# A change to a kernel

A Trainium2 kernel in raw Bass for eight cores. Each change is traced through the code before it is run; then its result is given, and at the end why.

## The inputs

From the reference program:

~~~python
D_MODEL = 1024
BATCH = 8
SEQ = 2048
DEPTH = 2
GRID_W = 64
CTX_LEN = 256
EPS = 1e-6
A_HEADS = 4
A_HEAD_DIM = 64
A_WIDTH = 2 * A_HEADS * A_HEAD_DIM
ROPE_THETA = 10000.0
ATTN_Q_BLOCK = 128
B_HEADS = 4
B_KEY_DIM = 128
B_VAL_DIM = 128
B_KEY_TOT = B_HEADS * B_KEY_DIM
B_WIDTH = B_HEADS * B_VAL_DIM
HGRN_CHUNK = 64
C_GROUPS = 4
C_GROUP_DIM = 128
C_WIDTH = C_GROUPS * C_GROUP_DIM
C_CHUNK = 128
D_WIDTH = 512
CONV_W = 3
EVEN_SPLITS = (A_WIDTH, A_WIDTH, A_WIDTH, A_WIDTH, B_KEY_TOT, B_WIDTH, B_KEY_TOT, B_KEY_TOT, B_WIDTH)
ODD_SPLITS = (C_WIDTH, C_WIDTH, C_WIDTH, D_WIDTH, D_WIDTH, D_WIDTH, D_WIDTH)
EVEN_IN = sum(EVEN_SPLITS)
ODD_IN = sum(ODD_SPLITS)
N_EVEN = (DEPTH + 1) // 2
N_ODD = DEPTH // 2
def setup_inputs(seed: int = 0) -> dict:
    key = jax.random.key(seed)
    ks = jax.random.split(key, 20)
    nrm = lambda k, shape, s: jax.random.normal(k, shape, jnp.float32) * s
    return {
        "x": nrm(ks[0], (BATCH, SEQ, D_MODEL), 1.0),
        "c": nrm(ks[1], (BATCH, D_MODEL), 1.0),
        "ctx": nrm(ks[2], (BATCH, CTX_LEN, D_MODEL), 1.0),
        "c_ctx": nrm(ks[3], (D_MODEL,), 1.0),
        "norm_gain": 1.0 + nrm(ks[4], (DEPTH, D_MODEL), 0.02),
        "ada_w": nrm(ks[5], (DEPTH, D_MODEL, 3 * D_MODEL), D_MODEL ** -0.5),
        "ada_b": nrm(ks[6], (DEPTH, 3 * D_MODEL), 0.02),
        "even_w_in": nrm(ks[7], (N_EVEN, D_MODEL, EVEN_IN), D_MODEL ** -0.5),
        "even_w_out": nrm(ks[8], (N_EVEN, A_WIDTH + B_WIDTH, D_MODEL), (A_WIDTH + B_WIDTH) ** -0.5),
        "attn_qk_gain": 1.0 + nrm(ks[9], (N_EVEN, 2, A_HEAD_DIM), 0.02),
        "attn_lambda": nrm(ks[10], (N_EVEN, 4, A_HEAD_DIM), 0.1),
        "attn_subln_gain": 1.0 + nrm(ks[11], (N_EVEN, 2 * A_HEAD_DIM), 0.02),
        "hgrn_lb_logits": nrm(ks[12], (2, N_EVEN + 1, B_KEY_TOT), 0.5),
        "hgrn_norm_gain": 1.0 + nrm(ks[13], (N_EVEN, B_VAL_DIM), 0.02),
        "odd_w_in": nrm(ks[14], (N_ODD, D_MODEL, ODD_IN), D_MODEL ** -0.5),
        "odd_w_out": nrm(ks[15], (N_ODD, C_WIDTH + D_WIDTH, D_MODEL), (C_WIDTH + D_WIDTH) ** -0.5),
        "gmlp_v_gain": 1.0 + nrm(ks[16], (N_ODD, C_WIDTH), 0.02),
        "gmlp_w_s": nrm(ks[17], (N_ODD, C_GROUPS, C_CHUNK, C_CHUNK), C_CHUNK ** -0.5),
        "gmlp_b_s": 1.0 + nrm(ks[18], (N_ODD, C_GROUPS, C_CHUNK), 0.02),
        "conv_w": nrm(ks[19], (N_ODD, CONV_W, D_WIDTH), CONV_W ** -0.5),
    }
~~~

## The kernel

This version passes the check below. Parts that the changes do not touch are left out, as marked.

~~~python
import numpy as np
import concourse.bass as bass
import concourse.mybir as mybir
from concourse.bass_utils import run_bass_kernel_spmd
from concourse.alu_op_type import AluOpType as ALU
F32 = mybir.dt.float32
BF16 = mybir.dt.bfloat16
AF = mybir.ActivationFunctionType
AX = mybir.AxisListType
D = 1024
SEQ = 2048
CTX = 256
NT = SEQ + CTX
EPS = 1e-6
LAM_INIT = 0.8 - 0.6 * 1.0
ENGINES = ("pe", "act", "dve", "pool", "sp")
class Waits:
    def __init__(self, engine):
        self.engine = engine
        self.reached = {}
    def wait_ge(self, sem, value):
        if value > self.reached.get(sem.name, 0):
            self.reached[sem.name] = value
            self.engine.wait_ge(sem, value)
    def at(self, instruction, sem, value):
        if value > self.reached.get(sem.name, 0):
            self.reached[sem.name] = value
            instruction._wait_ge(sem, value)
        return instruction
class Use:
    def __init__(self, bank, full, before, after):
        self.bank = bank
        self.full = full
        self.before = before
        self.after = after
# ... lines 36 to 38 left out
        self.through = [0] * 8
        self.turn = 0
    def take(self, bank, readers=1):
        before = self.through[bank]
# ... lines 43 to 46 left out
        bank = banks[self.turn % len(banks)]
# ... lines 48 to 52 left out
        self.top = 0
# ... lines 54 to 62 left out
    def f32(self, *shape):
        n = int(np.prod(shape))
        off = self.top
        self.top += n
        assert self.top <= self.n, ("arena overflow", self.top, self.n)
        return self.view(self.ap[:, off:off + n], shape)
    def bf16(self, *shape):
        n = int(np.prod(shape))
        nw = (n + 1) // 2
        off = self.top
        self.top += nw
        assert self.top <= self.n, ("arena overflow", self.top, self.n)
        return self.view(self.ap[:, off:off + nw].bitcast(BF16)[:, 0:n], shape)
# ... lines 76 to 78 left out
    engine, w = k.eng[e], k.w[e]
# ... lines 80 to 84 left out
ADA_FIRST = (2, 3, 0, 1)
ADA_LATER = ((0, 4), (0, 5), (1, 0), (1, 1), (1, 2), (1, 3), (1, 4), (1, 5))
def load_ada(k, out, l, n, sem):
    k.pool.dma_start(out=out, in_=k.adaw_d[l].rearrange("(k p) n -> p k n", p=128)[:, :, n * 512:(n + 1) * 512]).then_inc(sem, 16)
# ... lines 89 to 95 stand in the diff
            sp.dma_start(out=k.cs, in_=k.cs_d).then_inc(s["adab"], 16)
def pool_ada(k):
    pool, s = k.pool, k.s
    for i, n in enumerate(ADA_FIRST):
        load_ada(k, k.wada[i], 0, n, s["wada%d" % i])
    for g in (1, 2, 0, 3):
        pool.dma_start(out=k.wA[g], in_=k.ewA_d.rearrange("(k p) n -> p k n", p=128)[:, :, g * 512:(g + 1) * 512]).then_inc(s["wA%d" % g], 16)
    pool.memset(k.mh, -0.5)
    pool.memset(k.vaug[:, :, :, 128:130], 1.0)
def act_ada(k):
# ... lines 106 to 122 stand in the diff
    w.wait_ge(s["adab"], 32)
    for p in range(2):
        for half in range(2):
            to, of = slice(32 * half, 32 * half + 32), slice(64 * p + 32 * (1 - half), 64 * p + 32 * (1 - half) + 32)
            g_to = k.gqk[:, 64 * p + 32 * half:64 * p + 32 * half + 32].unsqueeze(1).to_broadcast([128, 16, 32])
            g_of = k.gqk[:, of].unsqueeze(1).to_broadcast([128, 16, 32])
            dve.tensor_tensor(out=k.tabC[:, :, p, to], in0=k.cs[:, :, 0:32], in1=g_to, op=ALU.mult)
            dve.scalar_tensor_tensor(out=k.tabS[:, :, p, to], in0=k.cs[:, :, 32:64], scalar=1.0 if half else -1.0, in1=g_of, op0=ALU.mult, op1=ALU.mult).then_inc(s["tab"], 1)
    dve.tensor_scalar(out=k.gS, in0=k.gS, scalar1=1.0 - LAM_INIT, scalar2=None, op0=ALU.mult)
    dve.tensor_tensor(out=k.lamb[:, 0:64], in0=k.lamb[:, 0:64], in1=k.lamb[:, 64:128], op=ALU.mult)
    dve.tensor_tensor(out=k.lamb[:, 128:192], in0=k.lamb[:, 128:192], in1=k.lamb[:, 192:256], op=ALU.mult).then_inc(s["lam"], 1)
# ... lines 134 to 164 stand in the diff
def with_q(t):
    return max(0, t - 1)
def qss_before(t):
    return 2 * t + max(0, t - 2)
def act_square_x(k, t):
    act, w, s = k.act, k.w["act"], k.s
    w.wait_ge(s["nsq"], t)
    sq = act.activation(out=k.junk, in_=k.xt[t % 3], func=AF.Square, accum_out=k.ssx[:, t:t + 1])
    w.at(sq, s["xt%d" % (t % 3)], 16 * (t // 3 + 1))
    sq.then_inc(s["nsq"], 1)
def sp_proj(k):
    sp, w, s = k.sp, k.w["sp"], k.s
# ... lines 177 to 187 stand in the diff
            w.wait_ge(s["hT"], t)
            w.wait_ge(s["xb"], t + 1)
            for c in range(8):
                mm = pe.transpose(out=pt[:, c, :], in_=k.xb[t % 2][:, c * 128:(c + 1) * 128], identity=k.identB)
            mm.then_inc(s["tr"], 1)
        if 0 <= step - 1 < N_TOK:
            t = step - 1
            lhs = k.hT[:, :, t * 128:(t + 1) * 128]
            b = 2 * (t % 2)
            w.wait_ge(s["hT"], t + 1)
            w.wait_ge(s["qk_read"], t - 1)
# ... lines 199 to 205 left out
            mm.then_inc(s["qk"], 1)
            w.wait_ge(s["wA2"], 16)
            w.wait_ge(s["v_out"], t)
# ... lines 209 to 211 left out
            if t >= 2:
                w.wait_ge(s["wA3"], 16)
                w.wait_ge(s["g_out"], t - 2)
# ... lines 215 to 231 stand in the diff
            ev.then_inc(s["hT"], 1)
        if step + 2 < N_TOK:
            act_square_x(k, step + 2)
        if 0 <= step - 1 < N_TOK:
            t = step - 1
            b, lo = 2 * (t % 2), 0 if t >= 2 else 512
            w.wait_ge(s["qss"], qss_before(t - 1) + 1 if t else 0)
            sq = act.activation(out=k.sq[:, lo:1024], in_=k.psum[:, b:b + 2, :].rearrange("p b n -> p (b n)")[:, lo:1024], func=AF.Square)
            w.at(sq, s["qk"], t + 1)
            sq.then_inc(s["sqk"], 1)
            ev = act.copy(out=k.vaug[:, t, :, 0:128], in_=k.bank(4).rearrange("p (h n) -> p h n", n=128))
            w.at(ev, s["v"], t + 1)
            ev.then_inc(s["v_out"], 1)
            if t >= 2:
# ... lines 246 to 261 stand in the diff
            w.wait_ge(s["qk_read"], t + 1)
            w.wait_ge(s["rope_add"], with_q(t))
            w.wait_ge(s["qss"], qss_before(t + 1))
            w.wait_ge(s["qktr"], t - 1)
            f = dve.tensor_tensor(out=k.qkb[t % 2][:, 64 * lo:1024].rearrange("p (g n) -> p g n", n=64), in0=k.qc[t % 2][:, 64 * lo:1024].rearrange("p (g n) -> p g n", n=64),
# ... lines 267 to 305 stand in the diff
        if 0 <= step + 1 < N_TOK:
            t = step + 1
            r = 1 if t < 2 else 0
            w.wait_ge(s["tr"], t - 1)
            w.wait_ge(s["nmod"], t + 1)
            pool.tensor_tensor(out=k.xb[t % 2], in0=k.xt[t % 3], in1=k.bc[r][:, 0:D], op=ALU.add).then_inc(s["xb"], 1)
        if step + 2 < N_TOK:
            t = step + 2
            w.wait_ge(s["nsq"], t + 1)
            pool.tensor_scalar(out=k.ssx[:, t:t + 1], in0=k.ssx[:, t:t + 1], scalar1=1.0 / D, scalar2=EPS, op0=ALU.mult, op1=ALU.add).then_inc(s["nrs"], 1)
            w.wait_ge(s["nrs"], 2 * t + 1)
            pool.tensor_tensor(out=k.rsx[:, t:t + 1], in0=k.ssx[:, t:t + 1], in1=k.mh[:, 0:1], op=ALU.pow).then_inc(s["nrs"], 1)
# ... lines 318 to 329 stand in the diff
def acc_bank(m, t):
    return (m * 4 + t) // 3
def acc_of(k, m, t):
    c = ((m * 4 + t) % 3) * 130
    return k.psum[:, acc_bank(m, t), c:c + 130]
# ... lines 335 to 338 left out
def sp_attn(k):
    sp, w, s = k.sp, k.w["sp"], k.s
    w.wait_ge(s["qkT"], N_TOK)
    sp.dma_start(out=k.grow2[0:1, :], in_=k.ng_d[1:2, :]).then_inc(s["grow2"], 16)
    for n, (l, c) in enumerate(ADA_LATER):
        w.wait_ge(s["row2"], later_rows(n - 1))
        sp.dma_start(out=k.bias2[n % 2][0:1, :], in_=k.adab_d[l:l + 1, c * 512:(c + 1) * 512]).then_inc(s["bias%d" % (n % 2)], 16)
        if n >= 1:
            w.wait_ge(s["row2"], later_rows(n))
            sp.dma_start(out=k.mods_d[0:1, (n - 1) * 512:n * 512], in_=k.row2[(n - 1) % 2][0:1, :]).then_inc(s["mods%d" % ((n - 1) % 2)], 16)
    w.wait_ge(s["row2"], later_rows(8))
    sp.dma_start(out=k.mods_d[0:1, 7 * 512:8 * 512], in_=k.row2[1][0:1, :]).then_inc(s["mods1"], 16)
    for p in range(2):
        w.wait_ge(s["mods%d" % p], 64)
    sp.dma_start(out=k.gate_bc[0], in_=k.mods_d[0, 0:D].partition_broadcast(128)).then_inc(s["gate_bc"], 16)
# ... lines 354 to 359 stand in the diff
        mm = pe.matmul(k.bank(3 + 2 * (g % 2) + m), lhsT=k.qkT[rows, 4 + b // 4, j * 128:(j + 1) * 128], rhs=k.qkT[rows, b // 4, q0:q0 + 512], start=True, stop=True)
        w.at(mm, s["exp"], g - 1)
    mm.then_inc(s["score"], 1)
def pe_yt(k, b):
    pe, w, s = k.pe, k.w["pe"], k.s
    pyt = k.bank_bf(7)[:, 0:512].rearrange("p (t c) -> p t c", c=128)
    n = later_chunk(b + 1)
    if n is not None:
        w.wait_ge(s["row2"], later_rows(n + 1))
    w.wait_ge(s["yT"], b)
    w.wait_ge(s["ep_y"], 5 * (b + 1))
    for t in range(4):
        mm = pe.transpose(out=pyt[:, t, :], in_=k.ep_y[:, (b % 2) * 4 + t, :], identity=k.identB)
# ... lines 373 to 385 stand in the diff
                first = (m * 4 + t) % 3 == 0
                if j == 0 and b > 0 and (m, t) == (1, 2):
                    pe_score(k, g + 3)
                mm = pe.matmul(acc_of(k, m, t)[:, 0:129], lhsT=k.Et[g % 3][:, m * 512 + t * 128:m * 512 + (t + 1) * 128], rhs=k.vaug[:, j, b // 4, 0:129],
                               start=(j == 0 and first), stop=(j == N_KEYS - 1), skip_group_check=True)
                if j == 0 and first and b > 0:
                    w.at(mm, s["acc"], 3 * (b - 1) + acc_bank(m, t) + 1)
        mm.then_inc(s["pv"], 1)
        n = later_chunk(b)
        if n is not None and j < 8:
# ... lines 396 to 398 left out
            mm = pe.matmul(k.bank(7)[0:1, :], lhsT=k.csT[:, j, 0:1], rhs=k.wa2[n % 2][:, j, :], start=(j == 0), stop=(j == 7))
            if j == 7:
                mm.then_inc(s["ada_mm"], 1)
        if b > 0 and j == 13:
            pe_yt(k, b - 1)
def act_attn(k):
    act, w, s = k.act, k.w["act"], k.s
    w.wait_ge(s["lam"], 2)
    act.activation(out=k.lamt[:, 2:4], in_=k.lamt[:, 0:2], func=AF.Exp).then_inc(s["lam_exp"], 1)
    for g in range(N_UNITS):
        w.wait_ge(s["pv"], g - 2)
# ... lines 410 to 415 stand in the diff
    dve.scalar_tensor_tensor(out=k.lamt[:, 4:5], in0=k.lamt[:, 3:4], scalar=-LAM_INIT, in1=k.lamt[:, 2:3], op0=ALU.add, op1=ALU.subtract).then_inc(s["lam"], 1)
    for b in range(N_BLOCKS):
        h, i = divmod(b, 4)
        acc = k.accS.rearrange("p (a c) -> p a c", c=130)
        w.wait_ge(s["pv"], N_KEYS * (b + 1))
        for bank, n in ((0, 390), (1, 390), (2, 260)):
# ... lines 422 to 424 left out
        dve.reciprocal(out=es[:, 0:8].unsqueeze(2), in_=acc[:, :, 128:129]).then_inc(s["ep"], 1)
# ... lines 426 to 433 left out
        for t in range(4):
            sl = (b % 2) * 4 + t
            w.wait_ge(s["ep"], 19 * b + 3 + t)
            dve.scalar_tensor_tensor(out=k.ep_f[:, 2 * sl + 1, :], in0=acc[:, t, 0:128], scalar=es[:, t:t + 1], in1=k.ep_f[:, 2 * sl, :], op0=ALU.mult, op1=ALU.add).then_inc(s["ep"], 1)
# ... lines 438 to 443 left out
        dve.tensor_scalar(out=es[:, 8:12], in0=es[:, 8:12], scalar1=1.0 / 128, scalar2=EPS, op0=ALU.mult, op1=ALU.add).then_inc(s["ep"], 1)
# ... lines 445 to 447 left out
            dve.scalar_tensor_tensor(out=k.ep_f[:, 2 * sl, :], in0=k.ep_f[:, 2 * sl + 1, :], scalar=es[:, 12 + t:13 + t], in1=k.gS, op0=ALU.mult, op1=ALU.mult).then_inc(s["ep"], 1)
        n = later_chunk(b + 1)
        if n is not None:
# ... lines 451 to 457 stand in the diff
                w.wait_ge(s["grow2"], 16)
                w.wait_ge(s["row2"], later_rows(n) + 1)
                add = dve.scalar_tensor_tensor(out=row, in0=row, scalar=1.0, in1=k.grow2[0:1, (c - 2) * 512:(c - 1) * 512], op0=ALU.add, op1=ALU.mult)
            add.then_inc(s["row2"], 1)
        w.wait_ge(s["ytr"], b + 1)
        dve.tensor_copy(out=k.yT[:, h, i * 512:(i + 1) * 512], in_=k.bank_bf(7)[:, 0:512]).then_inc(s["yT"], 1)
def pool_attn(k):
    pool, w, s = k.pool, k.w["pool"], k.s
    w.wait_ge(s["qkT"], N_TOK)
    for n in range(2):
        load_ada(k, k.wa2[n], ADA_LATER[n][0], ADA_LATER[n][1], s["wa2%d" % n])
    load_wvg(k)
# ... lines 470 to 476 stand in the diff
        pool.tensor_tensor(out=es[:, 12:16], in0=es[:, 8:12], in1=k.mh[:, 0:4], op=ALU.pow).then_inc(s["ep_y"], 1)
        w.wait_ge(s["ytr"], b - 1)
        for t in range(4):
# ... lines 480 to 543 left out
class HgrnUses:
# ... lines 545 to 548 left out
    def step(self, what, a, i):
# ... lines 550 to 578 left out
def sp_hgrn_consts(k):
    sp, w, s = k.sp, k.w["sp"], k.s
    w.wait_ge(s["score"], 8 * N_KEYS)
    for d in range(2):
        for e in range(2):
            sp.dma_start(out=k.lbl[:, d, e, :], in_=k.lbl_d[d, e].rearrange("(h p) -> p h", p=128), allow_slow_non_contiguous=True).then_inc(s["lbl"], 16)
    sp.dma_start(out=k.tri, in_=k.tri_d).then_inc(s["bconst"], 16)
    sp.dma_start(out=k.smask, in_=k.smask_d).then_inc(s["bconst"], 16)
    sp.dma_start(out=k.hgT, in_=k.hg_d.rearrange("(p o) -> p o", o=1), allow_slow_non_contiguous=True).then_inc(s["bconst"], 16)
def pe_hgrn(k):
# ... lines 589 to 592 left out
    for what, a, i in hgrn_order():
# ... lines 594 to 651 left out
        elif what == "U":
# ... lines 653 to 659 left out
            for d in range(2):
                c0 = block_tokens(pair_blocks(p)[d])[0] // 64
                for n, c in enumerate(group_chunks(i, d)):
                    half = c % 2
                    rows = slice(64 * half, 64 * half + 64)
# ... lines 665 to 693 left out
def act_hgrn(k):
# ... lines 695 to 699 left out
    for what, a, i in hgrn_order():
# ... lines 701 to 703 left out
        if what == "v":
            u = of["v", 0, i]
            w.wait_ge(s["full%d" % u.bank], u.full)
            act.copy(out=k.vtok[:, i, :], in_=k.bank(u.bank)).then_inc(s["free%d" % u.bank], 1)
# ... lines 708 to 711 left out
        elif what == "T":
# ... lines 713 to 719 left out
            act.copy(out=kt[:, :, 0:nt // 128, :], in_=pk[:, :, 0:nt // 128, :]).then_inc(s["free%d" % u.bank], 1)
# ... lines 721 to 745 left out
        elif what == "E":
            w.wait_ge(s["marg"], a + 1)
            for d in range(2):
                b = pair_blocks(p)[d]
                c0 = block_tokens(b)[0] // 64
                lo, hi = (0, nt // 64) if p else ((1, 4) if d == 0 else (0, 3))
# ... lines 752 to 754 left out
                act.activation(out=k.m[d][:, c0 + lo:c0 + hi], in_=k.marg[par][:, d, lo:hi], func=AF.Exp).then_inc(s["m"], 1)
# ... lines 756 to 762 left out
        elif what == "q":
            for d in range(2):
# ... lines 765 to 768 left out
                act.copy(out=k.qf[:, (b - 1) * 512:b * 512], in_=k.bank(u.bank)).then_inc(s["free%d" % u.bank], 1)
# ... lines 770 to 782 left out
def dve_hgrn(k):
# ... lines 784 to 790 left out
    dve.tensor_scalar(out=k.lbv[:, 0, :, :], in0=k.lbv[:, 0, :, :], scalar1=1.0, scalar2=None, op0=ALU.add).then_inc(s["lb_add"], 1)
# ... lines 792 to 795 left out
    dve.tensor_scalar(out=k.lbv[:, 2, :, :], in0=k.lbv[:, 0, :, :], scalar1=-1.0, scalar2=None, op0=ALU.add).then_inc(s["lbv"], 1)
    w.wait_ge(s["lbv"], 1)
    for what, a, i in hgrn_order():
# ... lines 799 to 803 left out
        if what == "mid":
# ... lines 805 to 816 left out
            dve.tensor_tensor(out=k.lall[:, 0:nch].unsqueeze(2), in0=G3[1][:, :, 63:64], in1=lfb[:, :, 63:64], op=ALU.add).then_inc(s["mid1"], 1)
            w.wait_ge(s["mid1"], a + 1)
            lo = 0 if p else 1
            dve.tensor_tensor(out=marg[:, 0, lo:nch].unsqueeze(2), in0=G3[0][:, lo:nch, 31:32], in1=k.lstb[0][:, cf + lo - 1:cf + nch - 1].unsqueeze(2), op=ALU.add)
            dve.tensor_tensor(out=k.lall[:, 8:8 + nch].unsqueeze(2), in0=k.lall[:, 0:nch].unsqueeze(2), in1=G3[1][:, :, 31:32], op=ALU.subtract).then_inc(s["mid2"], 1)
# ... lines 822 to 958 left out
def sp_wo0(k):
    sp, w, s = k.sp, k.w["sp"], k.s
# ... lines 961 to 964 left out
        sp.dma_start(out=k.o_stg[c % 3], in_=k.ewout_d[c * 128:(c + 1) * 128, :]).then_inc(s["wos%d" % (c % 3)], 16)
def sp_tail(k):
    sp, w, s = k.sp, k.w["sp"], k.s
# ... lines 968 to 973 left out
        sp.dma_start(out=k.o_xt[t], in_=k.x_d[t * 128:(t + 1) * 128, :]).then_inc(s["oxt%d" % t], 16)
    sp.dma_start(out=k.gate_bc[1], in_=k.mods_d[0, 3 * D:4 * D].partition_broadcast(128)).then_inc(s["gate_bc"], 16)
    sp.dma_start(out=k.bc1, in_=k.mods_d[0, D:3 * D].partition_broadcast(128)).then_inc(s["bc1"], 16)
    sp.dma_start(out=k.wsF, in_=k.ws_d.rearrange("g t s -> t g s")).then_inc(s["cconst"], 16)
    sp.dma_start(out=k.bsT, in_=k.bs_d.rearrange("g t -> t g"), allow_slow_non_contiguous=True).then_inc(s["cconst"], 16)
    sp.dma_start(out=k.vgS, in_=k.vg_d.partition_broadcast(128)).then_inc(s["cconst"], 16)
    for t in range(3):
        sp.dma_start(out=k.cwT[:, :, t], in_=k.cw_d[t].rearrange("(j p) -> p j", p=128), allow_slow_non_contiguous=True).then_inc(s["cw"], 16)
    for t in range(N_TILES):
        for u in us.o[t]:
            w.wait_ge(s["free%d" % u.bank], u.after)
        if t + 2 < N_TILES:
            sp.dma_start(out=k.o_xt[t % 2], in_=k.x_d[(t + 2) * 128:(t + 3) * 128, :]).then_inc(s["oxt%d" % (t % 2)], 16)
        sp.dma_start(out=k.out_d[t * 128:(t + 1) * 128, :], in_=k.xnew[t % 3]).then_inc(s["xst%d" % (t % 3)], 16)
    for c in range(8):
# ... lines 989 to 992 left out
        sp.dma_start(out=k.o_stg[c % 3], in_=k.owout_d[c * 128:(c + 1) * 128, :]).then_inc(s["wos%d" % (c % 3)], 16)
# ... lines 994 to 996 left out
    for i in range(4):
        sp.dma_start(out=k.xr[i], in_=k.out_d[i * 128:(i + 1) * 128, :]).then_inc(s["xr%d" % i], 16)
    for i in range(N_TILES):
        for u in uc.out[i]:
            w.wait_ge(s["free%d" % u.bank], u.after)
        sp.dma_start(out=k.out_d[i * 128:(i + 1) * 128, :], in_=k.xr[i % 4]).then_inc(s["store%d" % (i % 4)], 16)
        if i >= 1 and i + 3 < N_TILES:
            w.wait_ge(s["store%d" % ((i - 1) % 4)], 16 * ((i - 1) // 4 + 1))
            sp.dma_start(out=k.xr[(i - 1) % 4], in_=k.out_d[(i + 3) * 128:(i + 4) * 128, :]).then_inc(s["xr%d" % ((i - 1) % 4)], 16)
    for p in range(4):
        w.wait_ge(s["store%d" % p], 64)
def pe_tail(k):
# ... lines 1009 to 1011 left out
    for t in range(N_TILES + 3):
# ... lines 1013 to 1055 left out
        if 0 <= t - 1 < N_TILES:
            i, u = t - 1, us.t[t - 1]
            pt = k.bank_bf(u.bank).rearrange("p (j c) -> p j c", c=128)
# ... lines 1059 to 1063 left out
def act_tail(k):
# ... lines 1065 to 1067 left out
    for t in range(N_TILES + 3):
        if 0 <= t - 2 < N_TILES:
            i, u = t - 2, us.t[t - 2]
            pt = k.bank_bf(u.bank).rearrange("p (j c) -> p j c", c=128)
            ev = act.copy(out=k.h1[:, :, i * 128:(i + 1) * 128], in_=pt)
            w.at(ev, s["full%d" % u.bank], u.full)
            ev.then_inc(s["free%d" % u.bank], 1)
        if t < N_TILES:
            w.wait_ge(s["free%d" % us.o[t][0].bank], us.o[t][0].after)
            sq = act.activation(out=k.xm[t % 2], in_=k.xnew[t % 3], func=AF.Square, accum_out=k.t_stat[:, 0, t:t + 1])
            w.at(sq, s["free%d" % us.o[t][1].bank], us.o[t][1].after)
            sq.then_inc(s["t_sum"], 1)
        if 0 <= t - 2 < N_TILES:
# ... lines 1081 to 1084 left out
            ev = act.activation(out=k.c_gu[p], in_=k.bank(us.u[i].bank), func=AF.Gelu)
            w.at(ev, s["full%d" % us.u[i].bank], us.u[i].full)
            ev.then_inc(s["free%d" % us.u[i].bank], 1)
            w.wait_ge(s["c_vn"], i - 1)
            ev = act.activation(out=k.c_gv[p], in_=k.bank(us.v[i].bank), func=AF.Gelu)
            w.at(ev, s["full%d" % us.v[i].bank], us.v[i].full)
            ev.then_inc(s["free%d" % us.v[i].bank], 1)
            w.wait_ge(s["c_u"], i - 1)
            ev = act.activation(out=k.c_sg[p], in_=k.bank(us.g[i].bank), func=AF.Tanh, scale=0.5)
            w.at(ev, s["full%d" % us.g[i].bank], us.g[i].full)
            ev.then_inc(s["free%d" % us.g[i].bank], 1)
        if 0 <= t - 3:
            i, u = t - 3, us.y[t - 3]
            ev = act.copy(out=k.yT[:, 0:4, i * 128:(i + 1) * 128], in_=k.bank_bf(u.bank)[:, 0:512].rearrange("p (g c) -> p g c", c=128))
            w.at(ev, s["full%d" % u.bank], u.full)
            ev.then_inc(s["free%d" % u.bank], 1)
def dve_tail(k):
    dve, w, s = k.dve, k.w["dve"], k.s
    us = TailUses(k.bk["dve"])
    for t in range(N_TILES + 3):
        if t < N_TILES:
            for n in range(2):
# ... lines 1107 to 1112 left out
                dve.tensor_tensor(out=k.xnew[t % 3][:, n * 512:(n + 1) * 512], in0=k.bank(u.bank), in1=k.o_xt[t % 2][:, n * 512:(n + 1) * 512], op=ALU.add).then_inc(s["free%d" % u.bank], 1)
# ... lines 1114 to 1116 left out
        if 0 <= t - 3:
# ... lines 1118 to 1123 left out
            for g in range(4):
                ev = dve.scalar_tensor_tensor(out=k.c_y[i % 2][:, g * 128:(g + 1) * 128], in0=ps[:, g, :], scalar=k.bsT[:, g:g + 1], in1=k.c_gu[i % 2][:, g * 128:(g + 1) * 128], op0=ALU.add, op1=ALU.mult)
            ev.then_inc(s["free%d" % u.bank], 1)
# ... lines 1127 to 1131 left out
        if 0 <= t - 2 < N_TILES:
# ... lines 1133 to 1140 left out
            dve.tensor_scalar(out=k.c_st[:, i, 1:2], in0=k.c_st[:, i, 0:1], scalar1=1.0 / 512, scalar2=EPS, op0=ALU.mult, op1=ALU.add).then_inc(s["c_ms"], 1)
            w.wait_ge(s["free%d" % u.bank], u.after - 1)
            dve.scalar_tensor_tensor(out=sg, in0=sg, scalar=1.0, in1=k.bank(u.bank), op0=ALU.add, op1=ALU.mult).then_inc(s["free%d" % u.bank], 1)
            w.wait_ge(s["c_rs"], i + 1)
            dve.scalar_tensor_tensor(out=k.c_vn[i % 2], in0=gv, scalar=k.c_st[:, i, 2:3], in1=k.vgS, op0=ALU.mult, op1=ALU.mult).then_inc(s["c_vn"], 1)
def pool_tail(k):
# ... lines 1147 to 1152 left out
    for t in range(N_TILES + 2):
        if t < N_TILES:
            w.wait_ge(s["t_sum"], t + 1)
            pool.tensor_scalar(out=k.t_stat[:, 1, t:t + 1], in0=k.t_stat[:, 0, t:t + 1], scalar1=1.0 / D, scalar2=EPS, op0=ALU.mult, op1=ALU.add).then_inc(s["t_ms"], 1)
            w.wait_ge(s["t_ms"], t + 1)
            pool.tensor_tensor(out=k.t_stat[:, 2, t:t + 1], in0=k.t_stat[:, 1, t:t + 1], in1=k.mhalf, op=ALU.pow).then_inc(s["t_rstd"], 1)
# ... lines 1159 to 1161 left out
            pool.tensor_tensor(out=k.xm[t % 2], in0=k.xs[t % 2], in1=k.bc1[:, 0:D], op=ALU.add).then_inc(s["xm"], 1)
# ... lines 1163 to 1166 left out
        if 0 <= t - 2:
            i = t - 2
            w.wait_ge(s["c_ms"], i + 1)
            pool.tensor_tensor(out=k.c_st[:, i, 2:3], in0=k.c_st[:, i, 1:2], in1=k.mhalf, op=ALU.pow).then_inc(s["c_rs"], 1)
# ... lines 1171 to 1208 left out
def act_conv(k):
# ... lines 1210 to 1212 left out
    for n in range(17):
        if n < 16:
# ... lines 1215 to 1217 left out
            ev = act.copy(out=k.d_csb[n % 2], in_=k.bank(u.bank))
            w.at(ev, s["full%d" % u.bank], u.full)
            ev.then_inc(s["free%d" % u.bank], 1)
# ... lines 1221 to 1225 left out
        if n < 16:
# ... lines 1227 to 1229 left out
            ev = act.activation(out=k.d_sgd[n % 2], in_=k.bank(u.bank), func=AF.Silu)
            w.at(ev, s["full%d" % u.bank], u.full)
            ev.then_inc(s["free%d" % u.bank], 1)
def dve_conv(k):
# ... lines 1234 to 1236 left out
    for n in range(17):
# ... lines 1238 to 1244 left out
        if n >= 1:
            m = n - 1
            w.wait_ge(s["conv0"], m + 1)
            dve.scalar_tensor_tensor(out=k.cvt[m % 4], in0=zcols(k, m, 1), scalar=k.cwT[:, m // 4, 1:2], in1=k.cvt[m % 4], op0=ALU.mult, op1=ALU.add).then_inc(s["conv1"], 1)
# ... lines 1249 to 1254 left out
        if n >= 1:
# ... lines 1256 to 1258 left out
            dve.scalar_tensor_tensor(out=k.cvt[m % 4], in0=zcols(k, m, 2), scalar=k.cwT[:, m // 4, 2:3], in1=k.cvt[m % 4], op0=ALU.mult, op1=ALU.add).then_inc(s["conv2"], 1)
# ... lines 1260 to 1264 left out
    for i in range(N_TILES):
        for n in range(2):
# ... lines 1267 to 1270 left out
            dve.tensor_tensor(out=xr, in0=k.bank(u.bank), in1=xr, op=ALU.add).then_inc(s["free%d" % u.bank], 1)
# ... lines 1272 to 1292 left out
def lay_out(k, nc):
    NW = (nc.sbuf_bytes_remaining - 2048) // 4
    AR = Arena(nc.alloc_sbuf_tensor("arena", [128, NW], F32).ap())
    k.hT = AR.bf16(8, NT)
# ... lines 1297 to 1299 left out
    k.identF, k.cvT, k.gqk, k.lamb, k.gS = AR.f32(128), AR.f32(8, 2), AR.f32(128), AR.f32(256), AR.f32(128)
    PACK = AR.top - PK
    AR.top = PK
    k.pack = AR.f32(PACK)
    k.identB = AR.bf16(128)
# ... lines 1305 to 1307 left out
    AR.top = GB + D
    k.lbl, k.tri, k.smask, k.hgT = AR.f32(2, 2, 4), AR.f32(2, 128), AR.f32(512), AR.f32(1)
    assert AR.top <= P_TOP
    AR.top = P_TOP
    k.wA = [AR.bf16(8, 512) for _ in range(4)]
    QK = AR.top
    k.qkT = AR.bf16(8, NT)
    k.vaug = AR.bf16(18, 4, 130)
    GA = AR.top
    k.gateA = AR.bf16(16, 512)
    k.lamt, k.mh = AR.f32(8), AR.f32(16)
    k.csT = AR.bf16(8, 2)
    T = AR.top
    k.ssx, k.rsx = AR.f32(18), AR.f32(18)
    k.qss, k.qrs = [AR.f32(16) for _ in range(2)], [AR.f32(16) for _ in range(2)]
    T1 = AR.top
# ... lines 1324 to 1334 stand in the diff
    AR.top = GB
    k.bc[0] = AR.f32(2 * D)
    AR.top = GA + 2 * D
    k.bc[1] = AR.f32(2 * D)
    AR.top = YT
    k.tabC, k.tabS = AR.f32(16, 2, 64), AR.f32(16, 2, 64)
    k.xt, k.xb = [AR.f32(D) for _ in range(3)], [AR.bf16(D) for _ in range(2)]
    assert AR.top <= YT + 4 * SEQ
    AR.top = T
    k.Et = [AR.bf16(1024) for _ in range(3)]
    k.accS, k.ep_f, k.ep_y = AR.f32(8 * 130), AR.f32(16, 128), AR.bf16(8, 128)
    k.ep_s = [AR.f32(16) for _ in range(2)]
    AR.top = YT + 2 * SEQ
    k.grow2, k.bias2, k.row2 = AR.f32(D), [AR.f32(512) for _ in range(2)], [AR.f32(512) for _ in range(2)]
    AR.top = P_TOP + 4 * D
    k.wa2 = [AR.bf16(8, 512) for _ in range(2)]
    assert AR.top <= QK
    AR.top = P_TOP
    k.Smid = [AR.bf16(32, 128) for _ in range(2)]
    AR.top = P_TOP
# ... lines 1355 to 1377 left out
    AR.top = 0
# ... lines 1379 to 1381 left out
    AR.top = 0
    wD23 = [AR.bf16(4, 8, 128) for _ in range(2)]
    AR.top = P_TOP
# ... lines 1385 to 1390 left out
    AR.top = XT
    k.wD = [wD0, AR.bf16(4, 8, 128)] + wD23
    AR.top = WB
    k.o_wo = [AR.bf16(D) for _ in range(6)]
    Z = AR.top
    AR.top = HG_TOP
    k.o_wo += [AR.bf16(D) for _ in range(2)]
    AR.top = Z
# ... lines 1399 to 1415 left out
    AR.top = Z
# ... lines 1417 to 1453 left out
def sp_program(k):
# ... lines 1455 to 1458 left out
    stage_end(k, "sp")
    sp_wo0(k)
    sp_tail(k)
def build(debug=False):
    nc = bass.Bass("TRN2", target_bir_lowering=False)
    k = Kernel()
    def din(name, shape, dt=F32):
        return nc.dram_tensor(name, list(shape), dt, kind="ExternalInput").ap()
# ... lines 1467 to 1473 stand in the diff
    k.ewA_d = din("even_w_A", [D, 2048])
    k.ewB_d = din("even_w_B", [4, 128, 3 * 8 * 128])
    k.ewV_d = din("even_w_V", [128, 8 * 512])
    k.ewG_d = din("even_w_G", [128, 8 * 512])
    k.ewout_d = din("even_w_out", [D, D])
    k.lbl_d = din("lb_logits", [2, 2, 512])
    k.hg_d = din("hgrn_g", [128])
    k.owC_d = din("odd_w_C", [128, 3 * 8 * 512])
    k.owD_d = din("odd_w_D", [4, 128, 4 * 8 * 128])
    k.owout_d = din("odd_w_out", [D, D])
# ... lines 1484 to 1493 left out
    k.psum = nc.alloc_psum_tensor("psum", [128, 8, 512], F32).ap()
    k.bank = lambda i: k.psum[:, i, :]
    k.bank_bf = lambda i: k.psum[:, i, :].bitcast(BF16)
    k.s = Semaphores(nc)
    k.pe, k.act, k.dve, k.pool, k.sp = nc.tensor, nc.scalar, nc.vector, nc.gpsimd, nc.sync
# ... lines 1499 to 1507 left out
def _consts():
# ... lines 1509 to 1512 left out
    rows = SEQ // 64
    row = np.repeat(np.arange(rows, dtype=f32), 64)
# ... lines 1515 to 1527 left out
    _CONST.update(identF=ident, cos_sin=np.ascontiguousarray(cos_sin), tri=tri, smask=smask)
    return _CONST
def make_in_maps(x, c, ctx, c_ctx, norm_gain, ada_w, ada_b, even_w_in, even_w_out, attn_qk_gain,
                 attn_lambda, attn_subln_gain, hgrn_lb_logits, hgrn_norm_gain, odd_w_in, odd_w_out,
                 gmlp_v_gain, gmlp_w_s, gmlp_b_s, conv_w):
    f = lambda a: np.ascontiguousarray(np.asarray(a, dtype=np.float32))
    ewin = f(even_w_in)[0]
    rows = lambda a: f(a.reshape(8, 128, -1).transpose(1, 0, 2).reshape(128, -1))
    ewB = f(np.stack([np.concatenate([rows(ewin[:, g * 512 + h * 128:g * 512 + (h + 1) * 128]) for g in (4, 6, 7)], axis=1) for h in range(4)]))
    owin = f(odd_w_in)[0]
    owC = f(np.concatenate([rows(owin[:, g * 512:(g + 1) * 512]) for g in range(3)], axis=1))
# ... lines 1539 to 1545 stand in the diff
    ident = const.pop("identF")
    shared.update(const)
    vecs = np.tile(np.concatenate([f(attn_qk_gain)[0].reshape(128), f(attn_lambda)[0].reshape(256), f(attn_subln_gain)[0]])[None], (128, 1))
    x = f(x)
# ... lines 1550 to 1566 left out
~~~

## The check

Each version is built for the chip and then run in the instruction-level simulator with its race detector on. The run must end, and the outputs must be finite and agree with the reference within bounds. A version can fail by a data race, a semaphore race, a deadlock, NaN or inf, wrong values, a read of memory that it has not written, or a refusal by the build. The simulator fills memory that was never written with NaN and refuses most reads of bytes that still belong to an earlier tile.

## Change 1, to the kernel above

~~~diff
--- before.py
+++ after.py
@@ -89,7 +89,7 @@
 def sp_ada(k):
     sp, w, s = k.sp, k.w["sp"], k.s
     sp.dma_start(out=k.pack, in_=k.pack_d).then_inc(s["consts"], 16)
-    sp.dma_start(out=k.adab[0:2, :], in_=k.rows_d).then_inc(s["adab"], 16)
+    sp.dma_start(out=k.adab, in_=k.rows_d.partition_broadcast(128)).then_inc(s["adab"], 16)
     for t in range(3):
         sp.dma_start(out=k.xt[t], in_=norm_source(k, t)).then_inc(s["xt%d" % t], 16)
         if t == 0:
@@ -106,17 +106,15 @@
     act, w, s = k.act, k.w["act"], k.s
     w.wait_ge(s["consts"], 16)
     act.activation(out=k.csT, in_=k.cvT, func=AF.Silu).then_inc(s["csT"], 1)
-    for i, n in enumerate(ADA_FIRST):
-        if i < 2:
-            act_square_x(k, i)
-        w.wait_ge(s["bc_mm"], 2 * i + 1)
-        act.copy(out=k.bc[1][:, n * 512:(n + 1) * 512], in_=k.bank(4 + (2 * i) % 4)).then_inc(s["bc_ctx"], 1)
+    for t in range(2):
+        act_square_x(k, t)
 def dve_ada(k):
     dve, w, s = k.dve, k.w["dve"], k.s
     w.wait_ge(s["consts"], 16)
     dve.tensor_copy(out=k.identB, in_=k.identF)
+    w.wait_ge(s["csT"], 1)
     for r in range(2):
-        cp = dve.tensor_copy(out=k.sel[0:2, r, :], in_=k.identF[0:2, r:r + 1].to_broadcast([2, 128]))
+        cp = dve.tensor_copy(out=k.csB[:, r, :, :], in_=k.csT[:, :, r:r + 1].to_broadcast([128, 8, 128]))
     cp.then_inc(s["tab"], 1)
     dve.tensor_scalar(out=k.gqk[:, 0:64], in0=k.gqk[:, 0:64], scalar1=0.125, scalar2=None, op0=ALU.mult).then_inc(s["tab"], 1)
     w.wait_ge(s["tab"], 2)
@@ -134,31 +132,29 @@
     w.wait_ge(s["lam"], 1)
     dve.tensor_reduce(out=k.lamt[:, 0:1], in_=k.lamb[:, 0:64], op=ALU.add, axis=AX.X)
     dve.tensor_reduce(out=k.lamt[:, 1:2], in_=k.lamb[:, 128:192], op=ALU.add, axis=AX.X).then_inc(s["lam"], 1)
+    dve.tensor_scalar(out=k.adab[:, D:2 * D], in0=k.adab[:, D:2 * D], scalar1=1.0, scalar2=None, op0=ALU.add).then_inc(s["row"], 1)
+    w.wait_ge(s["row"], 1)
     for i, n in enumerate(ADA_FIRST):
-        row = k.Rrow[0:2, n * 512:(n + 1) * 512]
-        w.wait_ge(s["ada_mm"], i + 1)
-        add = dve.tensor_tensor(out=row, in0=k.bank(i)[0:2, :], in1=k.adab[0:2, n * 512:(n + 1) * 512], op=ALU.add)
-        if n >= 2:
-            add.then_inc(s["row"], 1)
-            w.wait_ge(s["row"], 2 * i + 1)
-            add = dve.scalar_tensor_tensor(out=row, in0=row, scalar=1.0, in1=k.adab[0:2, n * 512 + D:(n + 1) * 512 + D], op0=ALU.add, op1=ALU.mult)
-        add.then_inc(s["row"], 1)
-        w.wait_ge(s["bc_mm"], 2 * i + 2)
-        dve.tensor_copy(out=k.bc[0][:, n * 512:(n + 1) * 512], in_=k.bank(4 + (2 * i + 1) % 4)).then_inc(s["bc_x"], 1)
+        cols = slice(n * 512, (n + 1) * 512)
+        for r in (1, 0):
+            m = 2 * i + 1 - r
+            w.wait_ge(s["ada_mm"], m + 1)
+            add = dve.tensor_tensor(out=k.bc[r][:, cols], in0=k.bank(m), in1=k.adab[:, cols], op=ALU.add)
+            if n < 2:
+                add.then_inc(s["bc"], 1)
+            else:
+                add.then_inc(s["row"], 1)
+                w.wait_ge(s["row"], m + 2)
+                dve.tensor_tensor(out=k.bc[r][:, cols], in0=k.bc[r][:, cols], in1=k.adab[:, D + n * 512:D + (n + 1) * 512], op=ALU.mult).then_inc(s["bc"], 1)
 def pe_ada(k):
     pe, w, s = k.pe, k.w["pe"], k.s
-    w.wait_ge(s["csT"], 1)
+    w.wait_ge(s["tab"], 1)
     for i, n in enumerate(ADA_FIRST):
         w.wait_ge(s["wada%d" % i], 16)
-        for c in range(8):
-            mm = pe.matmul(k.bank(i)[0:2, :], lhsT=k.csT[:, c, :], rhs=k.wada[i][:, c, :], start=(c == 0), stop=(c == 7))
-        mm.then_inc(s["ada_mm"], 1)
-        w.wait_ge(s["tab"], 1)
-        w.wait_ge(s["row"], (2, 4, 5, 6)[i])
         for r in (1, 0):
-            m = 2 * i + (1 - r)
-            w.wait_ge(s["bc_ctx" if r else "bc_x"], i - 1)
-            pe.matmul(k.bank(4 + m % 4), lhsT=k.sel[0:2, r, :], rhs=k.Rrow[0:2, n * 512:(n + 1) * 512], start=True, stop=True).then_inc(s["bc_mm"], 1)
+            for c in range(8):
+                mm = pe.matmul(k.bank(2 * i + 1 - r), lhsT=k.csB[:, r, c, :], rhs=k.wada[i][:, c, :], start=(c == 0), stop=(c == 7))
+            mm.then_inc(s["ada_mm"], 1)
 N_TOK = 18
 def norm_source(k, t):
     return k.ctx_d[t * 128:(t + 1) * 128, :] if t < 2 else k.x_d[(t - 2) * 128:(t - 1) * 128, :]
@@ -177,11 +173,24 @@
     for t in range(3, N_TOK):
         w.wait_ge(s["xb"], t - 2)
         sp.dma_start(out=k.xt[t % 3], in_=norm_source(k, t)).then_inc(s["xt%d" % (t % 3)], 16)
+def pe_qk_transpose(k, t):
+    pe, w, s = k.pe, k.w["pe"], k.s
+    pt = k.bank_bf(7).rearrange("p (c n) -> p c n", n=128)
+    w.wait_ge(s["qkT"], t)
+    w.wait_ge(s["qkb"], t + 1)
+    for c in range(0 if t >= 2 else 4, 8):
+        mm = pe.transpose(out=pt[:, c, :], in_=k.qkb[t % 2][:, c * 128:(c + 1) * 128], identity=k.identB)
+    mm.then_inc(s["qktr"], 1)
+def act_qk_out(k, t):
+    act, w, s = k.act, k.w["act"], k.s
+    lo = 0 if t >= 2 else 4
+    ev = act.copy(out=k.qkT[:, lo:8, t * 128:(t + 1) * 128], in_=k.bank_bf(7).rearrange("p (c n) -> p c n", n=128)[:, lo:8, :])
+    w.at(ev, s["qktr"], t + 1)
+    ev.then_inc(s["qkT"], 1)
 def pe_proj(k):
     pe, w, s = k.pe, k.w["pe"], k.s
-    w.wait_ge(s["bc_ctx"], 4)
-    w.wait_ge(s["bc_x"], 4)
-    for step in range(N_TOK + 2):
+    w.wait_ge(s["bc"], 8)
+    for step in range(N_TOK + 1):
         if step < N_TOK:
             t = step
             pt = k.bank_bf(6).rearrange("p (c n) -> p c n", n=128)
@@ -215,17 +224,11 @@
                 for c in range(8):
                     mm = pe.matmul(k.bank(5), lhsT=lhs[:, c, :], rhs=k.wA[3][:, c, :], start=(c == 0), stop=(c == 7))
                 mm.then_inc(s["g"], 1)
-        if 0 <= step - 2:
-            t = step - 2
-            pt = k.bank_bf(7).rearrange("p (c n) -> p c n", n=128)
-            w.wait_ge(s["qkT"], t)
-            w.wait_ge(s["qkb"], t + 1)
-            for c in range(0 if t >= 2 else 4, 8):
-                mm = pe.transpose(out=pt[:, c, :], in_=k.qkb[t % 2][:, c * 128:(c + 1) * 128], identity=k.identB)
-            mm.then_inc(s["qktr"], 1)
+        if 0 <= step - 3:
+            pe_qk_transpose(k, step - 3)
 def act_proj(k):
     act, w, s = k.act, k.w["act"], k.s
-    for step in range(N_TOK + 2):
+    for step in range(N_TOK + 1):
         if step < N_TOK:
             ev = act.copy(out=k.hT[:, :, step * 128:(step + 1) * 128], in_=k.bank_bf(6).rearrange("p (c n) -> p c n", n=128))
             w.at(ev, s["tr"], step + 1)
@@ -246,16 +249,46 @@
                 ev = act.activation(out=k.gateA[:, t - 2, :], in_=k.bank(5), func=AF.Silu)
                 w.at(ev, s["g"], t - 1)
                 ev.then_inc(s["g_out"], 1)
-        if 0 <= step - 2:
-            t = step - 2
-            lo = 0 if t >= 2 else 4
-            ev = act.copy(out=k.qkT[:, lo:8, t * 128:(t + 1) * 128], in_=k.bank_bf(7).rearrange("p (c n) -> p c n", n=128)[:, lo:8, :])
-            w.at(ev, s["qktr"], t + 1)
-            ev.then_inc(s["qkT"], 1)
+        if 0 <= step - 3:
+            act_qk_out(k, step - 3)
 def dve_proj(k):
     dve, w, s = k.dve, k.w["dve"], k.s
     w.wait_ge(s["tab"], 6)
     for step in range(-1, N_TOK + 2):
+        if step + 1 < N_TOK:
+            t = step + 1
+            r = 1 if t < 2 else 0
+            w.wait_ge(s["bc"], 8)
+            m = dve.scalar_tensor_tensor(out=k.xt[t % 3], in0=k.xt[t % 3], scalar=k.rsx[:, t:t + 1], in1=k.bc[r][:, D:2 * D], op0=ALU.mult, op1=ALU.mult)
+            w.at(m, s["nrs"], 2 * t + 2)
+            m.then_inc(s["nmod"], 1)
+        if 0 <= step - 1 < N_TOK:
+            t = step - 1
+            b, lo = 2 * (t % 2), 0 if t >= 2 else 8
+            pq = k.psum[:, b:b + 2, :].rearrange("p b (g n) -> p b g n", n=64)
+            c4 = k.qc[t % 2].rearrange("p (b g n) -> p b g n", b=2, n=64)
+            d4 = k.qd.rearrange("p (b g n) -> p b g n", b=2, n=64)
+            w.wait_ge(s["qkb"], t - 1)
+            w.wait_ge(s["qk"], t + 1)
+            if t >= 2:
+                for p in range(2):
+                    dve.tensor_tensor(out=c4[:, p], in0=pq[:, p], in1=k.tabC[:, t - 2, p, :].unsqueeze(1).to_broadcast([128, 8, 64]), op=ALU.mult)
+            red = dve.tensor_reduce(out=k.qss[t % 2][:, lo:16], in_=k.sq[:, 64 * lo:1024].rearrange("p (g n) -> p g n", n=64), op=ALU.add, axis=AX.X)
+            w.at(red, s["sqk"], t + 1)
+            red.then_inc(s["qss"], 1)
+            w.wait_ge(s["qss"], qss_before(t) + 1)
+            dve.tensor_scalar(out=k.qss[t % 2][:, lo:16], in0=k.qss[t % 2][:, lo:16], scalar1=1.0 / 64, scalar2=EPS, op0=ALU.mult, op1=ALU.add).then_inc(s["qss"], 1)
+            if t < 2:
+                dve.tensor_tensor(out=c4[:, 1], in0=pq[:, 1], in1=k.gqk[:, 64:128].unsqueeze(1).to_broadcast([128, 8, 64]), op=ALU.mult).then_inc(s["qk_read"], 1)
+            else:
+                w.wait_ge(s["rope_add"], with_q(t) - 1)
+                for p in range(2):
+                    for half in range(2):
+                        d = dve.tensor_tensor(out=d4[:, p, :, 32 * half:32 * half + 32], in0=pq[:, p, :, 32 - 32 * half:64 - 32 * half],
+                                              in1=k.tabS[:, t - 2, p, 32 * half:32 * half + 32].unsqueeze(1).to_broadcast([128, 8, 32]), op=ALU.mult)
+                d.then_inc(s["qk_read"], 1)
+                w.wait_ge(s["qk_read"], t + 1)
+                dve.tensor_tensor(out=k.qc[t % 2][:, 512:1024], in0=k.qc[t % 2][:, 512:1024], in1=k.qd[:, 512:1024], op=ALU.add).then_inc(s["qss"], 1)
         if 0 <= step - 2:
             t = step - 2
             lo = 0 if t >= 2 else 8
@@ -267,39 +300,6 @@
                                   in1=k.qrs[t % 2][:, lo:16].unsqueeze(2).to_broadcast([128, 16 - lo, 64]), op=ALU.mult)
             w.at(f, s["qrs"], t + 1)
             f.then_inc(s["qkb"], 1)
-        if step + 1 < N_TOK:
-            t = step + 1
-            r = 1 if t < 2 else 0
-            w.wait_ge(s["bc_ctx" if r else "bc_x"], 4)
-            m = dve.scalar_tensor_tensor(out=k.xt[t % 3], in0=k.xt[t % 3], scalar=k.rsx[:, t:t + 1], in1=k.bc[r][:, D:2 * D], op0=ALU.mult, op1=ALU.mult)
-            w.at(m, s["nrs"], 2 * t + 2)
-            m.then_inc(s["nmod"], 1)
-        if 0 <= step - 1 < N_TOK:
-            t = step - 1
-            b, lo = 2 * (t % 2), 0 if t >= 2 else 8
-            red = dve.tensor_reduce(out=k.qss[t % 2][:, lo:16], in_=k.sq[:, 64 * lo:1024].rearrange("p (g n) -> p g n", n=64), op=ALU.add, axis=AX.X)
-            w.at(red, s["sqk"], t + 1)
-            red.then_inc(s["qss"], 1)
-            w.wait_ge(s["qkb"], t - 1)
-            pq = k.psum[:, b:b + 2, :].rearrange("p b (g n) -> p b g n", n=64)
-            c4 = k.qc[t % 2].rearrange("p (b g n) -> p b g n", b=2, n=64)
-            if t < 2:
-                dve.tensor_tensor(out=c4[:, 1], in0=pq[:, 1], in1=k.gqk[:, 64:128].unsqueeze(1).to_broadcast([128, 8, 64]), op=ALU.mult).then_inc(s["qk_read"], 1)
-            else:
-                d4 = k.qd.rearrange("p (b g n) -> p b g n", b=2, n=64)
-                for p in range(2):
-                    dve.tensor_tensor(out=c4[:, p], in0=pq[:, p], in1=k.tabC[:, t - 2, p, :].unsqueeze(1).to_broadcast([128, 8, 64]), op=ALU.mult)
-                w.wait_ge(s["rope_add"], with_q(t) - 1)
-                for p in range(2):
-                    for half in range(2):
-                        d = dve.tensor_tensor(out=d4[:, p, :, 32 * half:32 * half + 32], in0=pq[:, p, :, 32 - 32 * half:64 - 32 * half],
-                                              in1=k.tabS[:, t - 2, p, 32 * half:32 * half + 32].unsqueeze(1).to_broadcast([128, 8, 32]), op=ALU.mult)
-                d.then_inc(s["qk_read"], 1)
-            w.wait_ge(s["qss"], qss_before(t) + 1)
-            dve.tensor_scalar(out=k.qss[t % 2][:, lo:16], in0=k.qss[t % 2][:, lo:16], scalar1=1.0 / 64, scalar2=EPS, op0=ALU.mult, op1=ALU.add).then_inc(s["qss"], 1)
-            if t >= 2:
-                w.wait_ge(s["qk_read"], t + 1)
-                dve.tensor_tensor(out=k.qc[t % 2][:, 512:1024], in0=k.qc[t % 2][:, 512:1024], in1=k.qd[:, 512:1024], op=ALU.add).then_inc(s["qss"], 1)
 def pool_proj(k):
     pool, w, s = k.pool, k.w["pool"], k.s
     for step in range(-2, N_TOK + 1):
@@ -318,12 +318,12 @@
         if 0 <= step - 1 < N_TOK:
             t = step - 1
             lo = 0 if t >= 2 else 8
+            w.wait_ge(s["qss"], qss_before(t) + 2)
+            w.wait_ge(s["qkb"], t - 1)
+            pool.tensor_tensor(out=k.qrs[t % 2][:, lo:16], in0=k.qss[t % 2][:, lo:16], in1=k.mh[:, lo:16], op=ALU.pow).then_inc(s["qrs"], 1)
             if t >= 2:
                 w.wait_ge(s["qk_read"], t + 1)
                 pool.tensor_tensor(out=k.qc[t % 2][:, 0:512], in0=k.qc[t % 2][:, 0:512], in1=k.qd[:, 0:512], op=ALU.add).then_inc(s["rope_add"], 1)
-            w.wait_ge(s["qss"], qss_before(t) + 2)
-            w.wait_ge(s["qkb"], t - 1)
-            pool.tensor_tensor(out=k.qrs[t % 2][:, lo:16], in0=k.qss[t % 2][:, lo:16], in1=k.mh[:, lo:16], op=ALU.pow).then_inc(s["qrs"], 1)
 N_BLOCKS = 16
 N_KEYS = 18
 N_UNITS = N_BLOCKS * N_KEYS
@@ -354,6 +354,7 @@
 def pe_score(k, g):
     pe, w, s = k.pe, k.w["pe"], k.s
     b, j = divmod(g, N_KEYS)
+    w.wait_ge(s["qkT"], max(j + 1, 6) if b == 0 else N_TOK)
     q0 = CTX + (b % 4) * 512
     for m in range(2):
         rows = slice(64 * m, 64 * m + 64)
@@ -373,13 +374,19 @@
     mm.then_inc(s["ytr"], 1)
 def pe_attn(k):
     pe, w, s = k.pe, k.w["pe"], k.s
-    w.wait_ge(s["qkT"], N_TOK)
+    w.wait_ge(s["v_out"], N_TOK)
+    w.wait_ge(s["g_out"], N_TOK - 2)
+    w.wait_ge(s["hT"], N_TOK)
+    w.wait_ge(s["qk_read"], N_TOK)
     for g in range(2):
         pe_score(k, g)
+    pe_qk_transpose(k, N_TOK - 2)
     for g in range(N_UNITS):
         b, j = divmod(g, N_KEYS)
         if g + 2 < N_UNITS and (j != 1 or b == 0):
             pe_score(k, g + 2)
+        if g == 9:
+            pe_qk_transpose(k, N_TOK - 1)
         w.wait_ge(s["exp"], g + 1)
         for m in range(2):
             for t in range(4):
@@ -410,6 +417,10 @@
         e = act.activation(out=k.Et[g % 3], in_=k.psum[:, 3 + 2 * (g % 2):5 + 2 * (g % 2), :].rearrange("p b n -> p (b n)"), func=AF.Exp)
         w.at(e, s["score"], g + 1)
         e.then_inc(s["exp"], 1)
+        if g == 1:
+            act_qk_out(k, N_TOK - 2)
+        if g == 10:
+            act_qk_out(k, N_TOK - 1)
 def dve_attn(k):
     dve, w, s = k.dve, k.w["dve"], k.s
     w.wait_ge(s["lam_exp"], 1)
@@ -451,7 +462,7 @@
             row, (l, c) = k.row2[n % 2][0:1, :], ADA_LATER[n]
             w.wait_ge(s["bias%d" % (n % 2)], 16 * (n // 2 + 1))
             w.wait_ge(s["mods%d" % (n % 2)], 16 * (n // 2))
-            w.wait_ge(s["ada_mm"], 5 + n)
+            w.wait_ge(s["ada_mm"], 9 + n)
             add = dve.tensor_tensor(out=row, in0=k.bank(7)[0:1, :], in1=k.bias2[n % 2][0:1, :], op=ALU.add)
             if l == 1 and c in (2, 3):
                 add.then_inc(s["row2"], 1)
@@ -470,7 +481,7 @@
     for b in range(N_BLOCKS):
         n = later_chunk(b)
         if n is not None and n + 2 < len(ADA_LATER):
-            w.wait_ge(s["ada_mm"], 5 + n)
+            w.wait_ge(s["ada_mm"], 9 + n)
             load_ada(k, k.wa2[n % 2], ADA_LATER[n + 2][0], ADA_LATER[n + 2][1], s["wa2%d" % (n % 2)])
         es = k.ep_s[b % 2]
         w.wait_ge(s["ep"], 19 * b + 15)
@@ -1324,11 +1335,8 @@
     k.sq, k.qc, k.qd = AR.f32(1024), [AR.f32(1024) for _ in range(2)], AR.f32(1024)
     assert AR.top == T1 + 4 * D
     k.qkb, k.junk = [AR.bf16(1024) for _ in range(2)], AR.bf16(1024)
-    k.sel = AR.f32(2, 128)
     AR.top = T1
-    k.adab, k.cs = AR.f32(3 * D), AR.f32(16, 64)
-    AR.top = GA
-    k.Rrow = AR.f32(2 * D)
+    k.adab, k.cs, k.csB = AR.f32(3 * D), AR.f32(16, 64), AR.bf16(2, 8, 128)
     AR.top = QK
     k.wada = [AR.bf16(8, 512) for _ in range(4)]
     k.bc = [None, None]
@@ -1467,7 +1475,7 @@
     k.x_d = din("x", [SEQ, D])
     k.ctx_d = din("ctx", [CTX, D])
     k.pack_d = din("pack", [128, 656])
-    k.rows_d = din("rows", [2, 3 * D])
+    k.rows_d = din("rows", [3 * D])
     k.ng_d = din("norm_gain", [2, D])
     k.adaw_d = din("ada_w", [2, D, 3 * D])
     k.adab_d = din("ada_b", [2, 3 * D])
@@ -1539,7 +1547,7 @@
     owD = f(np.stack([np.concatenate([rows(owin[:, 1536 + g * 512 + j * 128:1536 + g * 512 + (j + 1) * 128]) for g in range(4)], axis=1) for j in range(4)]))
     shared = dict(
         norm_gain=f(norm_gain), ada_w=f(ada_w), ada_b=f(ada_b), even_w_A=f(ewin[:, 0:2048]), even_w_B=ewB, even_w_V=rows(ewin[:, 2560:3072]), even_w_G=rows(ewin[:, 4096:4608]), even_w_out=f(even_w_out)[0],
-        rows=f(np.tile(np.concatenate([f(ada_b)[0, 0:2 * D], f(norm_gain)[0]])[None], (2, 1))),
+        rows=np.concatenate([f(ada_b)[0, 0:2 * D], f(norm_gain)[0]]),
         lb_logits=f(hgrn_lb_logits), hgrn_g=f(hgrn_norm_gain)[0], odd_w_C=owC, odd_w_D=owD, odd_w_out=f(odd_w_out)[0],
         v_gain=f(gmlp_v_gain)[0], w_s=f(gmlp_w_s)[0], b_s=f(gmlp_b_s)[0], conv_w=f(conv_w)[0])
     const = dict(_consts())
~~~

### Trace

1. Hunks in order.
- `sp_ada`: `adab` is filled on 128 partitions from a flat `rows_d`.
- `act_ada`: the `bc[1]` copies go; two squares of x stay.
- `dve_ada`: `sel` becomes `csB`; new arithmetic writes `bc[r]` from banks 0-7, with semaphores `row` and `bc`.
- `pe_ada`: 64 matmuls use `csB` and fill banks 0-7; `ada_mm` reaches 8.
- `pe_qk_transpose` and `act_qk_out` are new helpers (bank 7, `qkb`, `qkT`); `pe_proj` and `act_proj` now lag by three steps and end at t=15.
- `dve_proj`: blocks reordered. `pool_proj`: pow before the rope add.
- `pe_score`: a wait on `qkT`. `pe_attn`: waits on `v_out`, `g_out`, `hT`, `qk_read`; transposes of tokens 16 and 17 moved into attention. `act_attn`: their copies at g=1 and g=10.
- `ada_mm` offsets go from 5 to 9. Layout: `sel` and `Rrow` go, `csB` arrives. Host `rows` becomes flat.

2. The ada arithmetic. `adab[:, D:2 * D]` gets +1 with `row`=1, and a wait for 1 follows. For i=0, n=2, r=1: m=0, `bank(0)`+`adab` goes into `bc[1]`, `row`=2, wait m+2=2, then a multiply by the gain at `D + 1024`, giving `bc`=1. At m=3 `row` is 5, wait 5. For n=0,1 there is only the add. `bc` ends at 4+4=8, matching `w.wait_ge(s["bc"], 8)`. The value (mm+b+1)*gain is the old one. Each operation takes at most one PSUM operand. The broadcast writer waits for `csT` 1, and PE waits for `tab` 1, which the `csB` copy raises. `ada_mm` 8 plus later chunks gives 9+n. This closes.

3. Does `csB` collide? T1 + `adab` 3072 + `cs` 1024 = T1+4096, so `csB` (1024 words) lies on T1+4096..5120, that is `qkb[0]` and `qkb[1]` of 512 words each. `junk` starts at T1+5120, so the early squares miss it. `qkb` is first written after DVE has seen `bc` 8, hence `ada_mm` 8. `adab` lies on `sq`, `qc[0]`, `qc[1]`; ACT writes `sq` only after `qk`, and PE passes `bc` 8 before that. This closes as well.

4. The projection lag. PE step 3 transposes t=0; step 18 transposes t=15, then the loop ends. ACT mirrors this. DVE step 18 runs the t=17 block and then f(16), the multiply into `qkb`; step 19 runs f(17). f(17) waits for `qktr` 16, which the t=15 transpose gives. No cycle appears there.

5. Entry to attention and deadlock. PE passes `qk_read` 18, does scores 0 and 1 (wait `qkT` 6), transposes 16 (wait `qkb` 17), then score 2 waits `exp` 1. ACT does exp 0, exp 1, then copies 16. At g=9 PE transposes 17 after `qkT` 17; ACT copies it after exp 10, whose score is issued at g=8. Score j=16 needs `qkT` 17 and is issued at g=14; j=17 is issued at g=15. The chain moves. Banks: scores use 3-6, accumulators 0-2, transposes 7; the waits on `v_out`, `g_out`, `hT`, `qk_read` free banks 0-6 from the projection's readers.

6. Do the buffers of attention still follow the last use of the projection's buffers in SBUF? The old `pe_attn` waited `qkT` 18 before any score, so every projection operation on tokens 16 and 17 was finished. That wait is gone. The layout outside the diff still reads `AR.top = T` and then `k.Et = [AR.bf16(1024) for _ in range(3)]`. From T: `ssx` 0-18, `rsx` 18-36, `qss` 36-68, `qrs` 68-100, `sq` 100-1124, `qc[0]` 1124-2148, `qc[1]` 2148-3172. `Et[0]` is 0-512, `Et[1]` 512-1024, `Et[2]` 1024-1536. So `Et[0]` covers all of `qss` and `qrs`, and `Et[2]` covers the first 412 words of `qc[0]`.

7. What orders exp 0 after the reads of `qrs`? exp 0 writes `Et[0]` after `score` 1, which follows PE's wait for `qk_read` 18. That increment is on `d.then_inc(s["qk_read"], 1)` for t=17. The reduce of `sq` and the scaling of `qss[1]` are issued before `d` on DVE.

8. After `d` come, on DVE: the k-half add, f(16) reading `k.qrs[t % 2]` = `qrs[0]` (68-84) and `qc[0]`, and f(17) reading `qrs[1]` (84-100). On Pool, pow(17) reads `qss[1]` and writes `qrs[1]` after `qss_before(17) + 2`. Pool's q-half rope add for t=17 waits `qk_read` 18 as well, and f(17) waits for that through `rope_add` 17.

9. Could ACT's own queue supply the order? At step 18 ACT does the square and copies of t=17 and `act_qk_out(k, 15)`, which needs `qktr` 16, hence f(15). `act_attn` then waits `lam` 2 (early), and g=0 waits `pv` -2, already met. PE's waits for `qkb` 17 and 18 stand after scores 0-1 and at g=9. Thus nothing leads from f(16), f(17) or pow(17) to exp 0.

10. Conflict: ACT writes T..T+512 while Pool writes `qrs[1]` and DVE reads `qrs[0]` and `qrs[1]`. The engines run independently and meet only through semaphores, as the Trainium skill's architecture overview states. exp 0 is released by the very increment that also releases the rope add ahead of f(17), so an overwrite of `qrs[1]` before its read is likely in time as well.

11. Remaining places. Exp 2 on `Et[2]` needs score 2, which PE issues after transpose 16 has passed `qkb` 17; so `qc[0]` of f(16) is safe. `ep_y` and `ep_f` overlap `qkb` only at the end of block 0, later than both transposes. The rest of `pool_proj` and the reordered `dve_proj` hold: pow(t) waits for `qkb` t-1 before reusing `qrs`.

12. Forecast. The fault met first is exp 0's write of `Et[0]` over `qss` and `qrs`, unordered with pow(17), f(16) and f(17). No schedule supplies the missing order, so the race detector should report it. Wrong values would be its consequence and rank behind it.

Verdict before the run: it fails with a data race (chance of passing: 4 in 100).

### Result

The version failed with a data race.

~~~text
PsumBankConflict: PSUM bank conflict (core 0): DVE READ(psum) and the earlier Activation READ(psum) both use PSUM bank 0, partitions 0-31, and nothing orders them: the earlier instruction is Activation instruction #16 and engine DVE is only synchronized with Activation instructions through #12.
Prior Instruction I-7962 : ACT Activation wait:S[qk]>=3 out=[dt.float32@arena_set+46492:[[52703, 128], [1, 1024]]] in=[dt.float32@psum_set:[[4096, 128], [1, 1024]], 0, 1, 0] func=ActivationFunctionType.Square  update:S[sqk]++1
Current Instruction I-9837 : DVE TensorTensor out=[dt.float32@arena_set+47516:[[52703, 128], [1, 512]]] in=[dt.float32@psum_set:[[4096, 128], [1, 512]], dt.float32@arena_set+9216:[[52703, 128], [0, 8], [1, 64]]] op=AluOpType.mult 
~~~

## Trying a fix

The message names DVE's read of bank 0 (512 columns, output in `qc`) and ACT's earlier `Square`, which waits `qk` 3 and reads banks 0 and 1: both belong to t=2. The change moved the `tabC` products ahead of the reduce, so they wait only for `qk` t+1, the count that also releases the `Square`. Formerly the reduce's wait for `sqk` t+1 stood before every DVE read of these banks. A repair can put `sqk` t+1 before the products; it implies `qk` t+1, because the `Square` waits for that. The order inside DVE can stay. A second fault stands behind it, found in steps 6 to 10: exp 0 writes `Et[0]` over `qss` and `qrs`. A wait for `qkb` 18 on ACT covers f(16), f(17), pow(17) and the rope adds without moving any buffer.

~~~diff
--- before.py
+++ after.py
@@ -270,5 +270,5 @@
             d4 = k.qd.rearrange("p (b g n) -> p b g n", b=2, n=64)
             w.wait_ge(s["qkb"], t - 1)
-            w.wait_ge(s["qk"], t + 1)
+            w.wait_ge(s["sqk"], t + 1)
             if t >= 2:
                 for p in range(2):
@@ -413,4 +413,5 @@
     w.wait_ge(s["lam"], 2)
     act.activation(out=k.lamt[:, 2:4], in_=k.lamt[:, 0:2], func=AF.Exp).then_inc(s["lam_exp"], 1)
+    w.wait_ge(s["qkb"], N_TOK)
     for g in range(N_UNITS):
         w.wait_ge(s["pv"], g - 2)
~~~

DVE's bank reads now follow ACT's square, and `qk_read` again certifies both readers to PE. The new ACT wait needs f(17), which needs `qktr` 16 from PE step 18, `qrs` 18 and `rope_add` 17; none of these needs exp 0, so no cycle arises. Scores 0 and 1 and the late transposes stay as the change placed them. The remaining risk is a left-out line, such as bank 7's use by `later_chunk`, which likely starts only in block 1. Chance of passing: 85 in 100.

The patched version passed the check.

The run confirms that both edits together pass; neither was run alone, so it does not show that the wait for `qkb` 18 was needed, and nothing was run on a chip. The `sqk` wait cures the reported conflict. The `qkb` wait gives up the overlap of exps 0 and 1 with f(16) and f(17). "`rope_add` 17" is false: `with_q(17)` is 16. "`qk_read` again certifies both readers to PE" is wrong in "again": in the failing version too the reduce, which waits for `sqk` t+1, stands on DVE before the instruction that raises `qk_read`. The forecast on `later_chunk` guessed at left-out lines.

## Why change 1 failed

Two engines' reads of one PSUM bank and quadrant must be ordered, by the check and the Trainium skill's PSUM page. For t=0 and 1 the failing version still reduces first, so t=2 is the earliest case. That page measured ScalarE-read against VectorE-read raising `PSUM_COLLISION` on 20 of 20 executes, mostly with wrong data, in accesses made to overlap.

The trace in hindsight. A data race was forecast, but not the one reported: steps 6 to 10 argue from `Et[0]` over `qss` and `qrs`, not from the bank.
Step 11, "the reordered `dve_proj` hold", is false: at t=2 the multiply reads bank 0 before any wait for `sqk` 3.
Step 12, "The fault met first is exp 0's write", is false: the conflict stands at t=2.
Step 8, "through `rope_add` 17", is false: `with_q(17)` is 16.
No message showed the `Et` race. By the code the patched version lacks it: exp 0 follows `qkb` 18, and f(17) behind that count waits for `qrs` 18.

To carry over. When a reorder on one engine moves a PSUM read above the instruction that waited for another engine's read of that bank, check that the new wait still orders the two readers; a producer's semaphore that releases both does not.
